# A change to a kernel

A Trainium2 kernel in Tile for eight cores. Each change is traced through the code before it is run; then its result is given, and at the end why.

## The inputs

From the reference program:

~~~python
D_MODEL = 1024
BATCH = 1
SEQ = 256
DEPTH = 2
HEAD_DIM = 64
MIX_WIDTH = D_MODEL
DIFF_WIDTH = MIX_WIDTH // 2
MOBA_WIDTH = MIX_WIDTH - DIFF_WIDTH
DIFF_HEADS = DIFF_WIDTH // (2 * HEAD_DIM)
DIFF_V_DIM = 2 * HEAD_DIM
MOBA_HEADS = MOBA_WIDTH // HEAD_DIM
PROJ_WIDTH = 3 * DIFF_WIDTH + 3 * MOBA_WIDTH
N_BIAS_HEADS = DIFF_HEADS + MOBA_HEADS
D_FF = ((8 * D_MODEL // 3 + 127) // 128) * 128
CONV_WIDTH = 3
DIFF_Q_BLOCK = 128
MOBA_BLOCK = 256
MOBA_TOPK = 3
MOBA_Q_CHUNK = 64
REL_BUCKETS = 32
REL_MAX_EXACT = REL_BUCKETS // 2
REL_MAX_DISTANCE = 1024
NORM_EPS = 1e-6
kernel_name = "hymba_diffattn_moba_convffn_trunk"
_drawn_inputs = setup_float32
def setup_float32(seed: int = 0) -> dict:
    key = jax.random.key(0)
    ks = jax.random.split(key, 14)
    f32 = jnp.float32
    nrm = lambda k, s: jax.random.normal(k, s, f32)
    resid = (2 * DEPTH) ** -0.5
    return {
        'x': nrm(ks[0], (BATCH, SEQ, D_MODEL)),
        'ln_attn_g': 1.0 + 0.02 * nrm(ks[1], (DEPTH, D_MODEL)),
        'w_in': nrm(ks[2], (DEPTH, D_MODEL, PROJ_WIDTH)) * D_MODEL ** -0.5,
        'qk_norm_g': 1.0 + 0.02 * nrm(ks[3], (DEPTH, 4, HEAD_DIM)),
        'diff_lambda': 0.1 * nrm(ks[4], (DEPTH, 4, HEAD_DIM)),
        'diff_subln_g': 1.0 + 0.02 * nrm(ks[5], (DEPTH, DIFF_V_DIM)),
        'w_out': nrm(ks[6], (DEPTH, MIX_WIDTH, D_MODEL)) * MIX_WIDTH ** -0.5 * resid,
        'ln_ffn_g': 1.0 + 0.02 * nrm(ks[7], (DEPTH, D_MODEL)),
        'w_up': nrm(ks[8], (DEPTH, D_MODEL, 2 * D_FF)) * D_MODEL ** -0.5,
        'conv_w': nrm(ks[9], (DEPTH, CONV_WIDTH, 2 * D_FF)) * CONV_WIDTH ** -0.5,
        'conv_b': 0.02 * nrm(ks[10], (DEPTH, 2 * D_FF)),
        'w_down': nrm(ks[11], (DEPTH, D_FF, D_MODEL)) * D_FF ** -0.5 * resid,
        'rel_bias': 0.5 * nrm(ks[12], (REL_BUCKETS, N_BIAS_HEADS)),
    }
def setup_float32(seed=0):
    import zlib
    import numpy as np
    out = dict(_drawn_inputs(seed))
    spreads = {}
    factors = {'ln_attn_g': 4.034,
     'qk_norm_g': 5.848,
     'diff_subln_g': 7.175,
     'ln_ffn_g': 4.862,
     'conv_b': 4.899}
    for name, (base, spread) in spreads.items():
        noise = np.random.default_rng([zlib.crc32(name.encode()), seed]).standard_normal(out[name].shape)
        drawn = base * np.exp(spread * noise) if base else spread * noise
        out[name] = __import__('jax').numpy.asarray(drawn.astype(out[name].dtype))
    for name, factor in factors.items():
        out[name] = (out[name] * factor).astype(out[name].dtype)
    return out
def setup_inputs():
    return {k: jnp.asarray(v).astype(jnp.bfloat16) for k, v in setup_float32(0).items()}
~~~

## The kernel

This version passes the check below.

~~~python
import math
import numpy as np
import ml_dtypes
import concourse.bass as bass
import concourse.tile as tile
from concourse import mybir
BF = mybir.dt.bfloat16
FP = mybir.dt.float16
F32 = mybir.dt.float32
AF = mybir.ActivationFunctionType
OP = mybir.AluOpType
AX = mybir.AxisListType
EPS = 1e-6
NEG = -1.0e30
MT = [(0, 128), (128, 128), (256, 96)]
def input_shard_spec():
    c8 = ("core_a", "core_b", "hbm")
    return {"w_out": (None, None, c8), "w_down": (None, c8, None)}
def _bucket(n):
    n = np.maximum(n, 0)
    nf = np.maximum(n, 16).astype(np.float32)
    large = 16 + (np.log(nf / np.float32(16)) / np.float32(math.log(1024 / 16)) * np.float32(16)).astype(np.int32)
    large = np.minimum(large, 31)
    return np.where(n < 16, n, large)
def _consts():
    c = np.zeros((128, 640), np.float32)
    c[:, 0:128] = np.eye(128)
    c[0:64, 128:192] = 1.0 / 64
    c[64:128, 192:256] = 1.0 / 64
    c[:, 256:384] = 1.0 / 1024
    c[:, 384:512] = 1.0 / 128
    c[:, 512:640] = np.fliplr(np.eye(128))
    e = np.zeros((33, 384), np.float32)
    for j in range(384):
        dist = 255 - j
        if dist >= 0:
            e[int(_bucket(np.array([dist]))[0]), j] = 1.0
        else:
            e[32, j] = NEG
    f = np.zeros((2, 128, 264), np.float32)
    f[0, :, 0:256] = 1.0
    f[1, :, 0:64] = 1.0
    f[1, :, 192:256] = 1.0
    f[0, :, 256], f[0, :, 257], f[0, :, 258] = 1.0, -0.5, 0.0
    f[1, :, 256], f[1, :, 257], f[1, :, 258] = 0.0, 0.0, 1.0
    return c.astype(ml_dtypes.bfloat16), e.astype(ml_dtypes.bfloat16), f.astype(ml_dtypes.bfloat16)
def kernel(tc, ins, outs):
    nc = tc.nc
    x_in, w_in, w_out, w_up, w_down = ins["x"], ins["w_in"], ins["w_out"], ins["w_up"], ins["w_down"]
    out = outs[0]
    V, A, T, G = nc.vector, nc.scalar, nc.tensor, nc.gpsimd
    np_c, np_e, np_f = _consts()
    c_dram = nc.inline_tensor(np_c, "consts_a")
    e_dram = nc.inline_tensor(np_e, "consts_e")
    f_dram = nc.inline_tensor(np_f, "consts_f")
    pid = nc.sync.partition_id()
    c4 = pid % 4
    g4 = pid // 4
    cbase = c4 * 128 + g4 * 1536
    apid = nc.scalar.partition_id()
    ac4, ag4 = apid % 4, apid // 4
    gpid = nc.gpsimd.partition_id()
    gg4 = gpid // 4
    scr = nc.dram_tensor("bias_scr", [2, 384], BF)
    LAM0 = [0.8 - 0.6 * math.exp(-0.3 * i) for i in range(2)]
    with tc.sbuf_pool(name="sb", bufs=1) as P, tc.psum_pool(name="ps", bufs=7) as PS, tc.psum_pool(name="pw", bufs=1) as PW, tc.sbuf_pool(name="wk", bufs=2) as W:
        A.preload_act_table_set("natural_log_exp_and_others")
        def ps(shape, dtype=F32):
            return PS.tile(shape, dtype, name="ps", tag="ps")
        def wt(shape, dtype, name):
            return W.tile(shape, dtype, name=name, tag=name)
        def bc(ap, axis, n):
            shp = list(ap.shape)
            if axis == 1:
                return ap.rearrange("p (o t) -> p o t", o=1).to_broadcast([shp[0], n, shp[1]])
            return ap.rearrange("p (t o) -> p t o", o=1).to_broadcast([shp[0], shp[1], n])
        D, DA, DG = nc.sync.dma_start, nc.scalar.dma_start, nc.gpsimd.dma_start
        xtok = P.tile([128, 2, 1024], BF, name="xtok")
        xsl = P.tile([128, 2, 128], BF, name="xsl")
        win = [P.tile([128, 3, 8, 128], BF, name=f"win{l}") for l in range(2)]
        wo = [P.tile([128, 8, 128], BF, name=f"wo{l}") for l in range(2)]
        wup = [P.tile([128, 8, 2, 352], BF, name=f"wup{l}") for l in range(2)]
        wdn = [P.tile([128, 3, 1024], BF, name=f"wdn{l}") for l in range(2)]
        cst = P.tile([128, 640], BF, name="cst")
        fcs = P.tile([128, 264], BF, name="fcs")
        rows = P.tile([8, 128], BF, name="rows")
        rowg = P.tile([16, 128], BF, name="rowg")
        rows2 = P.tile([6, 128], BF, name="rows2")
        lamr = P.tile([128, 2, 4, 64], BF, name="lamr")
        esel = P.tile([33, 384], BF, name="esel")
        relb = P.tile([32, 4], BF, name="relb")
        cw = P.tile([16, 352], BF, name="cw")
        cb = P.tile([128, 2, 2, 352], BF, name="cb")
        bsel = P.tile([33, 2], BF, name="bsel")
        bias = P.tile([128, 2, 256], BF, name="bias")
        ident, blk64, on1k, on128, flip = (cst[:, 128 * i:128 * i + 128] for i in range(5))
        def load_win(l, s):
            return D(out=win[l][:, s], in_=w_in[l, :, bass.ds(cbase + 512 * s, 128)].rearrange("(t p) c -> p t c", p=128))
        def load_wo(l):
            return D(out=wo[l][:], in_=w_out[l].rearrange("(t p) c -> p t c", p=128))
        def load_up(l, g, hf):
            return D(out=wup[l][:, 4 * hf:4 * hf + 4, g, :], in_=w_up[l, 512 * hf:512 * hf + 512, bass.ds(pid * 352 + 2816 * g, 352)].rearrange("(t p) c -> p t c", p=128))
        def load_dn(l, t):
            o, n = MT[t]
            return D(out=wdn[l][0:n, t, :], in_=w_down[l, o:o + n])
        V.memset(cw[:], 0.0)
        V.memset(bsel[32:33, :], 1.0)
        epsb = P.tile([128, 1], F32, name="epsb")
        V.memset(epsb[:], EPS)
        eps2 = P.tile([128, 1], F32, name="eps2")
        V.memset(eps2[:], EPS * EPS)
        epsf = P.tile([128, 128], F32, name="epsf")
        V.memset(epsf[:], EPS)
        eps8 = P.tile([128, 2, 128], BF, name="eps8")
        V.tensor_copy(eps8[:, 0, :], epsf[:])
        V.tensor_tensor(eps8[:, 1, :], epsf[:], eps8[:, 0, :], op=OP.subtract)
        one8 = P.tile([128, 128], BF, name="one8")
        V.memset(one8[:], 1.0)
        G.memset(cb[:], 0.0)
        ub = [P.tile([128, 2, 258], FP, name=f"ub{t}") for t in range(3)]
        for t in range(3):
            V.memset(ub[t][:, :, 0:2], 0.0)
        D(out=xtok[:, 0], in_=x_in[0, 0:128])
        D(out=cst[:], in_=c_dram[:, :])
        D(out=rowg[:], in_=ins["ln_attn_g"].rearrange("l (k p) -> (l k) p", p=128))
        DA(out=relb[:, 0:1], in_=ins["rel_bias"][:, bass.ds(ac4, 1)])
        DA(out=relb[:, 1:3], in_=ins["rel_bias"][:, bass.ds(ac4 * 2 + 4, 2)])
        DA(out=fcs[:], in_=f_dram[bass.ds(ag4, 1)].rearrange("o p f -> (o p) f"))
        DA(out=esel[:], in_=e_dram[:, :])
        D(out=xtok[:, 1], in_=x_in[0, 128:256])
        for s in (1, 0, 2):
            load_win(0, s)
        for d in range(2):
            DG(out=rows[:, 64 * d:64 * d + 64], in_=ins["qk_norm_g"].rearrange("l i d -> (l i) d"))
        for g in range(2):
            DG(out=cw[8 * g:8 * g + 6, :], in_=ins["conv_w"][:, :, bass.ds(gpid * 352 + 2816 * g, 352)].rearrange("l j c -> (l j) c"))
        DG(out=lamr[:], in_=ins["diff_lambda"][:, :, :].partition_broadcast(128))
        DG(out=rows2[4:6, :], in_=ins["diff_subln_g"][:, :])
        DG(out=xsl[:], in_=x_in[0, :, bass.ds(gpid * 128, 128)].rearrange("(a p) c -> p a c", p=128))
        DG(out=rows2[0:2, :], in_=ins["ln_attn_g"][:, bass.ds(gpid * 128, 128)])
        DG(out=rows2[2:4, :], in_=ins["ln_ffn_g"][:, bass.ds(gpid * 128, 128)])
        for g in range(2):
            DG(out=cb[0:1, :, g, :], in_=ins["conv_b"][:, bass.ds(gpid * 352 + 2816 * g, 352)].rearrange("(o l) c -> o l c", o=1))
        yT = [[P.tile([128, 8, 128], FP, name=f"yT{l}{a}") for a in range(2)] for l in range(2)]
        x2T = [[P.tile([128, 8, 128], BF, name=f"x2T{l}{a}") for a in range(2)] for l in range(2)]
        st2 = [[P.tile([128, 128], BF, name=f"st2{l}{a}") for a in range(2)] for l in range(2)]
        rb = [[P.tile([128, 8, 128], BF, name=f"rb{l}{a}") for a in range(2)] for l in range(2)]
        x3T = [P.tile([128, 8, 128], BF, name=f"x3T{a}") for a in range(2)]
        st3 = [P.tile([128, 128], BF, name=f"st3{a}") for a in range(2)]
        oall = [P.tile([128, 1024], BF, name=f"oall{a}") for a in range(2)]
        for t in sum(st2, []) + st3:
            G.memset(t[:], 0.0)
        stats = sum(st2, []) + st3
        shared = sum(yT, []) + sum(x2T, []) + sum(st2, []) + sum(rb, []) + x3T + st3 + oall
        idf = P.tile([128, 128], FP, name="idf")
        gA = P.tile([128, 16], F32, name="gA")
        gT = P.tile([128, 48], F32, name="gT")
        flg = P.tile([128, 8], F32, name="flg")
        fd, nh, fm = flg[:, 0:1], flg[:, 1:2], flg[:, 2:3]
        gqk = P.tile([128, 2], F32, name="gqk")
        cf = P.tile([128, 2], F32, name="cf")
        subg = P.tile([128, 2], F32, name="subg")
        dg = P.tile([128, 2, 2, 3, 3, 128], BF, name="dg")
        cwT = P.tile([128, 3, 16], F32, name="cwT")
        vmask = fcs[:, 0:256].rearrange("p (m e) -> p m e", m=2)
        kn = [P.tile([128, 256], FP, name=f"kn{l}") for l in range(2)]
        vm = [P.tile([128, 2, 2, 128], FP, name=f"vm{l}") for l in range(2)]
        xg0 = [P.tile([128, 8, 128], FP, name=f"xg0{a}") for a in range(2)]
        gate_on = {}
        def hold(name, ins_):
            gate_on[name] = ins_.ins
        def after(dma, name):
            tc.add_manual_dep(dma.ins, gate_on[name].name, mybir.DependencyInfo(mybir.DependencyClass.Sync, mybir.DependencyReason.DATA), reason="load pacing")
        with tc.collective(replica_groups=[list(range(8))], shared_outs=[t[0:8] if t in stats else t[:] for t in shared], sems=len(shared)) as cc, tc.manual_schedule(engines={mybir.EngineType.PE, mybir.EngineType.Activation, mybir.EngineType.DVE, mybir.EngineType.Pool, mybir.EngineType.SP}):
            sems = list(cc.sems)
            def exchange(dst, src, pattern, rearr=False):
                s = sems.pop(0)
                if rearr:
                    n = cc.remote_dma_broadcast_einops(dst, src, remote_sem=s, rearrange=pattern)
                else:
                    n = cc.remote_dma_broadcast_einops(dst, src, remote_sem=s, repeat=pattern)
                cc.wait_inc(s, n, acquire=[dst])
            def warm(n):
                for _ in range(n):
                    pw = PW.tile([128, 512], F32, name="pw", tag="pw")
                    T.matmul(pw[:], lhsT=ident, rhs=cst[:, 0:512], start=True, stop=True)
            def setup_bias():
                V.tensor_copy(idf[:], ident)
                tr = ps([128, 16], BF)
                T.transpose(tr[:], rowg[:], ident[0:16, 0:16])
                V.tensor_copy(gA[:], tr[:])
                V.tensor_copy(flg[:], fcs[:, 256:264])
                bt = P.tile([32, 2], F32, name="bt")
                V.tensor_scalar(bt[:], relb[:, 1:3], flg[0:32, 2:3], None, op0=OP.mult)
                for i in range(2):
                    V.scalar_tensor_tensor(bsel[0:32, i:i + 1], relb[:, 0:1], flg[0:32, 0:1], bt[:, i:i + 1], op0=OP.mult, op1=OP.add)
                bv = ps([2, 384])
                T.matmul(bv[:], lhsT=bsel[:], rhs=esel[:], start=True, stop=True)
                bvs = P.tile([2, 384], BF, name="bvs")
                V.tensor_copy(bvs[:], bv[:])
                D(out=scr[:, :], in_=bvs[:])
                s_ap = scr[:, :]
                D(out=bias[:], in_=bass.AP(s_ap.tensor, s_ap.offset, [[1, 128], [384, 2], [1, 256]]))
            def setup_qk():
                trb = ps([128, 8], BF)
                T.transpose(trb[:], rows[:], ident[0:8, 0:8])
                V.tensor_copy(gT[:, 0:8], trb[:])
                yield 0.2
                gg = P.tile([128, 4], F32, name="gg")
                for i in range(4):
                    V.scalar_tensor_tensor(gg[:, i:i + 1], gT[:, 2 * i:2 * i + 1], 0.125, gT[:, 2 * i + 1:2 * i + 2], op0=OP.mult, op1=OP.mult)
                for l in range(2):
                    V.tensor_scalar(gg[:, 2 * l + 1:2 * l + 2], gg[:, 2 * l + 1:2 * l + 2], fm, None, op0=OP.mult)
                    V.scalar_tensor_tensor(gqk[:, l:l + 1], gg[:, 2 * l:2 * l + 1], fd, gg[:, 2 * l + 1:2 * l + 2], op0=OP.mult, op1=OP.add)
            def setup_lam():
                lp = P.tile([128, 2, 2, 64], F32, name="lp")
                V.tensor_tensor(lp[:], lamr[:, :, 0::2, :], lamr[:, :, 1::2, :], op=OP.mult)
                yield 0.4
                ls = P.tile([128, 4], F32, name="ls")
                V.tensor_reduce(ls[:], lp[:].rearrange("p l i d -> p (l i) d"), axis=AX.X, op=OP.add)
                yield 0.4
                le = P.tile([128, 4], F32, name="le")
                A.activation(le[:], ls[:], AF.Exp)
                yield 0.3
                for l in range(2):
                    V.scalar_tensor_tensor(cf[:, l:l + 1], le[:, 2 * l + 1:2 * l + 2], -LAM0[l], le[:, 2 * l:2 * l + 1], op0=OP.add, op1=OP.subtract)
                    V.scalar_tensor_tensor(cf[:, l:l + 1], cf[:, l:l + 1], fd, fm, op0=OP.mult, op1=OP.add)
            def setup_out():
                trb = ps([128, 6], BF)
                T.transpose(trb[:], rows2[:], ident[0:6, 0:6])
                V.tensor_copy(gT[:, 32:38], trb[:])
                yield 0.2
                for l in range(2):
                    V.tensor_scalar(subg[:, l:l + 1], gT[:, 36 + l:37 + l], 1.0 - LAM0[l], None, op0=OP.mult)
                    V.scalar_tensor_tensor(subg[:, l:l + 1], subg[:, l:l + 1], fd, fm, op0=OP.mult, op1=OP.add)
            def setup_conv():
                for t, (o, n) in enumerate(MT):
                    tr2 = ps([128, 16], BF)
                    T.transpose(tr2[0:n, :], cw[:, o:o + n], ident[0:16, 0:16])
                    V.tensor_copy(cwT[0:n, t, :], tr2[0:n, :])
            def conv_diag(l, t):
                o, n = MT[t]
                for g in range(2):
                    for j in range(3):
                        c = 8 * g + 3 * l + j
                        V.tensor_scalar(dg[0:n, l, g, t, j, 0:n], ident[0:n, 0:n], cwT[0:n, t, c:c + 1], None, op0=OP.mult)
                    yield 0.4
            def norm_in(a):
                htok = wt([128, 1024], FP, f"htok{a}")
                ssq = wt([128, 1], F32, f"ssq{a}")
                A.activation(htok[:], xtok[:, a, :], AF.Square, accum_out=ssq[:])
                lnx = wt([128, 1], F32, f"lnx{a}")
                A.activation(lnx[:], ssq[:], AF.Ln, scale=1.0 / 1024, bias=epsb[:])
                rx = wt([128, 1], F32, f"rx{a}")
                A.activation(rx[:], lnx[:], AF.Exp, scale=-0.5)
                yield 1.8
                V.tensor_scalar(htok[:], xtok[:, a, :], rx[:], None, op0=OP.mult)
                yield 0.4
                for hf in range(2):
                    tp = ps([128, 4, 128], FP)
                    for k in range(4):
                        T.transpose(tp[:, k, :], htok[:, (4 * hf + k) * 128:(4 * hf + k + 1) * 128], idf[:])
                    V.tensor_tensor(xg0[a][:, 4 * hf:4 * hf + 4, :], tp[:], bc(gA[:, 4 * hf:4 * hf + 4], 2, 128), op=OP.mult)
                    yield 0.6
            def attn(l, a):
                nk = a + 1
                tok = slice(128 * a, 128 * a + 128)
                wi = win[l]
                xT = xg0[a] if l == 0 else x3T[a]
                pkq = ps([128, 2, 128])
                for i, s in enumerate((1, 0)):
                    for k in range(8):
                        mm = T.matmul(pkq[:, i, :], lhsT=wi[:, s, k, :], rhs=xT[:, k, :], start=k == 0, stop=k == 7)
                        if i == 0 and k == 0:
                            hold(f"attn{l}{a}", mm)
                yield 0.9
                ksq = wt([128, 2, 128], FP if l == 0 else BF, f"ksq{l}{a}")
                A.activation(ksq[:], pkq[:], AF.Square)
                pv = ps([128, 128])
                for k in range(8):
                    T.matmul(pv[:], lhsT=xT[:, k, :], rhs=wi[:, 2, k, :], start=k == 0, stop=k == 7)
                yield 0.5
                pn_ = ps([128, 2, 128])
                if l:
                    mt = ps([128, 1])
                    mm = T.matmul(mt[:], lhsT=st3[a][:], rhs=one8[:, 0:1], start=True, stop=True)
                    hold(f"stat3{a}", mm)
                    for i in range(2):
                        T.matmul(pn_[:], lhsT=eps8[:, i, :], rhs=bc(st3[a][:], 1, 2), start=i == 0, stop=False)
                T.matmul(pn_[:], lhsT=blk64, rhs=ksq[:], start=l == 0, stop=True)
                if l == 0:
                    V.tensor_tensor(vm[l][:, a], bc(pv[:], 1, 2), vmask, op=OP.mult)
                yield 0.3
                rkq = wt([128, 2, 128], F32, f"rkq{a}")
                A.activation(rkq[:], pn_[:], AF.Ln, bias=(eps2 if l else epsb)[:])
                if l:
                    rt = wt([128, 2], F32, f"rt{a}")
                    A.activation(rt[:, 0:1], mt[:], AF.Ln, bias=epsb[:])
                yield 0.6
                A.activation(rkq[:], rkq[:], AF.Exp, scale=-0.5)
                if l:
                    A.activation(rt[:, 1:2], rt[:, 0:1], AF.Exp, scale=-0.5)
                yield 0.55
                V.tensor_tensor(kn[l][:, tok], pkq[:, 0, :], rkq[:, 0, :], op=OP.mult)
                qn = wt([128, 128], FP, f"qn{a}")
                V.scalar_tensor_tensor(qn[:], pkq[:, 1, :], gqk[:, l:l + 1], rkq[:, 1, :], op0=OP.mult, op1=OP.mult)
                scs = []
                for m in range(2):
                    sc = ps([128, 128 * nk])
                    T.matmul(sc[:], lhsT=flip, rhs=bias[:, m, 128 * (1 - a):256], start=True, stop=False)
                    scs.append(sc)
                yield 0.6
                for m in range(2):
                    T.matmul(scs[m][:], lhsT=qn[64 * m:64 * m + 64, :], rhs=kn[l][64 * m:64 * m + 64, 0:128 * nk], start=False, stop=True)
                yield 0.25
                if l:
                    V.scalar_tensor_tensor(vm[l][:, a], bc(pv[:], 1, 2), rt[:, 1:2], vmask, op0=OP.mult, op1=OP.mult)
                pes, sms = [], []
                for m in range(2):
                    nmx = wt([128, 1], F32, f"nmx{m}{a}")
                    V.tensor_reduce(nmx[:], scs[m][:], axis=AX.X, op=OP.max, negate=True)
                    yield 0.3
                    pe = wt([128, 128 * nk], FP, f"pe{m}{a}")
                    sm = wt([128, 1], F32, f"sm{m}{a}")
                    A.activation(pe[:], scs[m][:], AF.Exp, bias=nmx[:], accum_out=sm[:])
                    pes.append(pe)
                    sms.append(sm)
                yield 0.35
                pts = []
                for m in range(2):
                    rec = wt([128, 1], F32, f"rec{m}{a}")
                    V.reciprocal(rec[:], sms[m][:])
                    pn = wt([128, 128 * nk], FP, f"pn{m}{a}")
                    if m == 0:
                        V.tensor_scalar(pn[:], pes[m][:], rec[:], None, op0=OP.mult)
                    else:
                        V.tensor_scalar(pn[:], pes[m][:], rec[:], cf[:, l:l + 1], op0=OP.mult, op1=OP.mult)
                    yield 0.25
                    tp = ps([128, nk, 128], FP)
                    for kt in range(nk):
                        T.transpose(tp[:, kt, :], pn[:, kt * 128:(kt + 1) * 128], idf[:])
                    pt = wt([128, nk, 128], FP, f"pt{m}{a}")
                    pts.append((pt, tp))
                for m in range(2):
                    yield 0.2
                    if m == 0:
                        V.tensor_copy(pts[m][0][:], pts[m][1][:])
                    else:
                        A.copy(pts[m][0][:], pts[m][1][:])
                yield 0.3
                py = ps([128, 128])
                for m in range(2):
                    for kt in range(nk):
                        T.matmul(py[:], lhsT=vm[l][:, kt, m, :], rhs=pts[m][0][:, kt, :], start=m + kt == 0, stop=m == 1 and kt == nk - 1)
                yield 0.3
                ysq = wt([128, 128], BF, f"ysq{a}")
                A.activation(ysq[:], py[:], AF.Square)
                yield 0.35
                pyn = ps([128, 128])
                T.matmul(pyn[:], lhsT=on128, rhs=ysq[:], start=True, stop=True)
                yield 0.2
                ry = wt([128, 128], F32, f"ry{a}")
                A.activation(ry[:], pyn[:], AF.Ln, bias=epsb[:])
                yield 0.35
                A.activation(ry[:], ry[:], AF.Exp, scale=nh)
                yield 0.4
                ys = wt([128, 128], FP, f"ys{a}")
                V.scalar_tensor_tensor(ys[:], py[:], subg[:, l:l + 1], ry[:], op0=OP.mult, op1=OP.mult)
                yield 0.3
                exchange(yT[l][a][:], ys[:], "R p f -> S p R f")
                yield 1.7
            resid = {}
            def send_x(px, gcol, xdst, sdst, key):
                xs = wt([128, 128], BF, f"xs{key[-1]}")
                V.tensor_scalar(xs[:], px[:], gT[:, gcol:gcol + 1], None, op0=OP.mult)
                sq = wt([128, 128], BF, f"sq{key[-1]}")
                A.activation(sq[:], px[:], AF.Square)
                yield 0.3
                exchange(xdst, xs[:], "R p f -> S p R f")
                pst = ps([1, 128])
                T.matmul(pst[:], lhsT=on1k[:, 0:1], rhs=sq[:], start=True, stop=True)
                yield 0.2
                srow = wt([1, 128], BF, f"srow{key[-1]}")
                V.tensor_copy(srow[:], pst[:])
                yield 0.25
                exchange(sdst, srow[:], "R p f -> S (R p) f")
                hi = P.tile([128, 128], BF, name=f"hi{key}")
                lo = P.tile([128, 128], BF, name=f"lo{key}")
                A.copy(hi[:], px[:])
                yield 0.4
                V.tensor_tensor(lo[:], px[:], hi[:], op=OP.subtract)
                resid[key] = (hi, lo)
            def proj(l, a):
                px = ps([128, 128])
                if l == 0:
                    T.matmul(px[:], lhsT=xsl[:, a, :], rhs=ident, start=True, stop=False)
                else:
                    for i in range(2):
                        T.matmul(px[:], lhsT=ident, rhs=resid[f"m{a}"][i][:], start=i == 0, stop=False)
                for h in range(8):
                    mm = T.matmul(px[:], lhsT=wo[l][:, h, :], rhs=yT[l][a][:, h, :], start=False, stop=h == 7)
                    if h == 0:
                        hold(f"proj{l}{a}", mm)
                yield 0.55
                yield from send_x(px, 34 + l, x2T[l][a][:], st2[l][a][0:8], f"p{l}{a}")
                yield 0.9
            def ffn(l, a):
                xT = x2T[l][a]
                act = wt([128, 3, 128], BF, f"act{a}")
                lo = 2 + 128 * a
                pus, pcs = [], []
                rr = wt([128, 128], F32, f"rr{a}")
                def silu(t):
                    n = MT[t][1]
                    pc = pcs[t]
                    ee = wt([128, 128], F32, f"ee{a}")
                    A.activation(ee[0:n], pc[0:n, 0, :], AF.Exp, scale=-1.0)
                    yield 0.35
                    e1 = wt([128, 128], F32, f"e1{a}")
                    V.tensor_scalar(e1[0:n], ee[0:n], 1.0e18, 1.0, op0=OP.min, op1=OP.add)
                    yield 0.2
                    A.activation(ee[0:n], e1[0:n], AF.Ln)
                    yield 0.35
                    A.activation(e1[0:n], ee[0:n], AF.Exp, scale=-1.0)
                    yield 0.35
                    ag = wt([128, 128], F32, f"ag{a}")
                    V.tensor_tensor(ag[0:n], pc[0:n, 0, :], e1[0:n], op=OP.mult)
                    V.tensor_tensor(act[0:n, t, :], pc[0:n, 1, :], ag[0:n], op=OP.mult)
                def conv(t):
                    o, n = MT[t]
                    V.tensor_tensor(ub[t][0:n, :, lo:lo + 128], pus[t][0:n], bc(rr[0:n], 1, 2), op=OP.mult)
                    yield 0.35
                    pc = ps([128, 2, 128])
                    pcs.append(pc)
                    for g in range(2):
                        T.matmul(pc[0:n, g, :], lhsT=cb[:, l, g, o:o + n], rhs=one8[:], start=True, stop=False)
                        for j in range(3):
                            T.matmul(pc[0:n, g, :], lhsT=dg[0:n, l, g, t, j, 0:n], rhs=ub[t][0:n, g, 128 * a + j:128 * a + j + 128], start=False, stop=j == 2)
                def up(t):
                    o, n = MT[t]
                    pu = ps([128, 2, 128])
                    pus.append(pu)
                    for g in range(2):
                        for k in range(8):
                            mm = T.matmul(pu[0:n, g, :], lhsT=wup[l][:, k, g, o:o + n], rhs=xT[:, k, :], start=k == 0, stop=k == 7)
                            if t == 0 and g == 0 and k == 0:
                                hold(f"ffn{l}{a}", mm)
                up(0)
                yield 0.4
                pst = ps([128, 128])
                mm = T.matmul(pst[:], lhsT=one8[:], rhs=st2[l][a][:], start=True, stop=True)
                hold(f"stat2{l}{a}", mm)
                yield 0.5
                A.activation(rr[:], pst[:], AF.Ln, bias=epsb[:])
                yield 0.4
                up(1)
                A.activation(rr[:], rr[:], AF.Exp, scale=-0.5)
                yield 0.35
                yield from conv(0)
                up(2)
                yield 0.5
                yield from conv(1)
                yield 0.1
                yield from silu(0)
                yield from conv(2)
                yield from silu(1)
                yield from silu(2)
                yield 0.35
                part = wt([128, 8, 128], BF, f"part{a}")
                for i in range(4):
                    pd = ps([128, 2, 128])
                    for m in range(2):
                        mm = 2 * i + m
                        for t, (o, n) in enumerate(MT):
                            T.matmul(pd[:, m, :], lhsT=wdn[l][0:n, t, mm * 128:(mm + 1) * 128], rhs=act[0:n, t, :], start=t == 0, stop=t == 2)
                    yield 0.35
                    if i % 2 == 0:
                        A.copy(part[:, 2 * i:2 * i + 2, :], pd[:])
                    else:
                        V.tensor_copy(part[:, 2 * i:2 * i + 2, :], pd[:])
                yield 0.4
                exchange(rb[l][a][:], part[:], "R p S f -> S p R f", rearr=True)
                yield 1.7
            def merge(l, a):
                hi, lo = resid[f"p{l}{a}"]
                pr = ps([128, 128])
                if l == 0:
                    T.matmul(pr[:], lhsT=ident, rhs=hi[:], start=True, stop=False)
                    T.matmul(pr[:], lhsT=ident, rhs=lo[:], start=False, stop=False)
                    for r in range(8):
                        mm = T.matmul(pr[:], lhsT=ident, rhs=rb[l][a][:, r, :], start=False, stop=r == 7)
                        if r == 0:
                            hold(f"merge{l}{a}", mm)
                    yield 0.55
                    yield from send_x(pr, 33, x3T[a][:], st3[a][0:8], f"m{a}")
                    yield 0.9
                else:
                    T.matmul(pr[:], lhsT=hi[:], rhs=ident, start=True, stop=False)
                    T.matmul(pr[:], lhsT=lo[:], rhs=ident, start=False, stop=False)
                    for r in range(8):
                        T.matmul(pr[:], lhsT=rb[l][a][:, r, :], rhs=ident, start=False, stop=r == 7)
                    yield 0.55
                    os_ = wt([128, 128], BF, f"os{a}")
                    V.tensor_copy(os_[:], pr[:])
                    yield 0.3
                    exchange(oall[a][:], os_[:], "R p f -> S p (R f)")
                    yield 1.7
                    D(out=out[0, 128 * a:128 * a + 128, :], in_=oall[a][:])
                    yield 0.1
            def stream(a):
                for l in range(2):
                    yield from attn(l, a)
                    yield from proj(l, a)
                    yield from ffn(l, a)
                    if l == 0 and a == 1:
                        pass
                    yield from merge(l, a)
            def need(name):
                while name not in gate_on:
                    yield 0.3
            def setup():
                yield from setup_qk()
                yield 0.3
                setup_conv()
                yield 0.2
                yield from conv_diag(0, 0)
                yield from setup_lam()
                yield from conv_diag(0, 1)
                yield from conv_diag(0, 2)
                yield from setup_out()
                yield 2.0
                for t in range(3):
                    yield from conv_diag(1, t)
            def loads():
                load_wo(0)
                for hf in range(2):
                    for g in range(2):
                        load_up(0, g, hf)
                for t in range(3):
                    load_dn(0, t)
                yield from need("stat201")
                for s in (1, 0, 2):
                    after(load_win(1, s), "stat201")
                after(load_wo(1), "stat201")
                yield from need("stat31")
                for hf in range(2):
                    for g in range(2):
                        after(load_up(1, g, hf), "stat31")
                yield from need("stat211")
                for t in range(3):
                    after(load_dn(1, t), "stat211")
            def run(*streams):
                clock = [[t0, i, s] for i, (t0, s) in enumerate(streams)]
                while clock:
                    c = min(clock)
                    try:
                        c[0] += next(c[2])
                    except StopIteration:
                        clock.remove(c)
            setup_bias()
            T_SETUP, T_LOADS, T_B = 3.0, 6.0, 5.0
            def head_stream(a):
                yield from norm_in(a)
                yield from stream(a)
            run((0.0, head_stream(0)), (T_B, head_stream(1)), (T_SETUP, setup()), (T_LOADS, loads()))
~~~

## The check

Each version is built for the chip and then run in the instruction-level simulator with its race detector on. The run must end, and the outputs must be finite and agree with the reference within bounds. A version can fail by a data race, a semaphore race, a deadlock, NaN or inf, wrong values, a read of memory that it has not written, or a refusal by the build. The simulator fills memory that was never written with NaN and refuses most reads of bytes that still belong to an earlier tile. Tile gives a tile its slot at its first write; tiles of one tag take their slots in the order in which the code first writes them, while other ready work may be reordered; a deadlock over slots is found when the kernel is built. The race detector takes semaphore waits and drains, with what follows from them, as order. Queue order serves between TensorE's matmuls and transposes, except in the row-tile case below; on another engine it does not order a compute instruction's write after an earlier compute instruction's read, whatever the distance. It also counts as data races, when nothing orders them, two engines on one PSUM bank and 32-partition quadrant, reads included; two matmuls from different row tiles of one tiling mode into one bank and quadrant; and two Pool instructions in which different Q7 cores both read or both write the same 16 partitions, the cores being counted from each operand's start partition. A wait on an engine's compute instruction covers its earlier compute instructions. Most reads of SBUF or PSUM bytes last written under another tensor's name are refused, padding included.

## Change 1, to the kernel above

~~~diff
--- before.py
+++ after.py
@@ -171,7 +171,7 @@
             gate_on[name] = ins_.ins
         def after(dma, name):
             tc.add_manual_dep(dma.ins, gate_on[name].name, mybir.DependencyInfo(mybir.DependencyClass.Sync, mybir.DependencyReason.DATA), reason="load pacing")
-        with tc.collective(replica_groups=[list(range(8))], shared_outs=[t[0:8] if t in stats else t[:] for t in shared], sems=len(shared)) as cc, tc.manual_schedule(engines={mybir.EngineType.PE, mybir.EngineType.Activation, mybir.EngineType.DVE, mybir.EngineType.Pool, mybir.EngineType.SP}):
+        with tc.collective(replica_groups=[list(range(8))], shared_outs=[t[0:8] if t in stats else t[:] for t in shared], sems=len(shared)) as cc, tc.manual_schedule(engines={mybir.EngineType.Pool, mybir.EngineType.SP}):
             sems = list(cc.sems)
             def exchange(dst, src, pattern, rearr=False):
                 s = sems.pop(0)
@@ -558,7 +558,7 @@
                     except StopIteration:
                         clock.remove(c)
             setup_bias()
-            T_SETUP, T_LOADS, T_B = 3.0, 6.0, 5.0
+            T_SETUP, T_LOADS, T_B = 3.0, 6.0, 1.2
             def head_stream(a):
                 yield from norm_in(a)
                 yield from stream(a)
~~~

### Trace

1. The hunks.
   - Hunk 1: `tc.manual_schedule(engines={...})` keeps only Pool and SP. PE, Activation and DVE lose their fixed code order and go to Tile's scheduler. This touches every matmul, PSUM tag `ps` (7 slots), the `W` tags (2 slots) and accumulation groups sharing a bank.
   - Hunk 2: `T_B` goes from 5.0 to 1.2. `head_stream(1)` is traced 1.2 behind `head_stream(0)`. This touches trace order, the `gate_on` names and the overlap of `ps` tiles. No buffer, shape or index changes.

2. Does stream 1 read anything traced before its writer? Both streams yield the same numbers in `norm_in`, `attn`, `proj`, `ffn` and `merge`, so each stream 1 segment is traced exactly 1.2 after its twin.
   - `attn(0,1)` reads `kn[l][..., 0:256]` and `vm[l][:, 0]`; stream 0 wrote `kn[l][..., 0:128]` and `vm[l][:, 0]` one lag earlier, and stream 1 itself writes the other columns of `kn[l]` before the read.
   - `ffn(0,1)` reads `ub[t]` from column 128. Columns 128 and 129 come from a=0, which writes 2..129 in the same-named segment, 1.2 earlier.
   - The halo is therefore written, under that name, before the read.

3. Do setup values still precede their readers? `gqk`, `cf`, `subg` and `dg` are read first by stream 0. Its clock against `setup()` (3.0) and `loads()` (6.0) is unchanged, and stream 1 remains later than stream 0.

4. Do the paced loads precede stream 0's reads?
   - `win[1]` follows `stat201`, traced 1.2 after `stat200` plus at most one 0.3 poll. `attn(1,0)` comes after the whole remainder of `ffn(0,0)` and `merge(0,0)`.
   - `wup[1]` follows `stat31`, 1.2 after `stat30`. `ffn(1,0)` begins after the rest of `attn(1,0)` and `proj(1,0)`.
   - `wdn[1]` follows `stat211`, about 1.5 after `stat210`. From that matmul to the `pd` loop the yields already sum past 2 by `yield from conv(1)`.
   - The shorter lag widens all three margins.

5. Can the gates form a cycle? `load_dn(1)` waits for the `stat211` matmul. That matmul needs `st2[1][1]` and one `ps` slot, not `wdn[1]`. The `pd` tiles needing `wdn[1]` are first written after it. SP stays in code order, each gate traced before its load. No cycle.

6. Can seven `ps` slots deadlock with the streams closer? What matters is a holder whose last access needs a tile not yet placed.
   - In `attn` at l=1, `pkq` needs `pn_` (through `rkq`) and `pv` needs `mt` (through `rt`): two such holders.
   - `py` needs `pyn`: one. In `ffn`, `pu` tiles wait on `rr`, hence on `pst`; `up(1)` comes after `pst`, so only `pu0` is held that way.
   - `sc0`/`sc1`, `tp`, `pc`, `px`, `pr` and `pd` free through work that needs no later tile. `px` and `pr` wait on exchanges traced earlier.
   - Two streams give at most four such holders, under seven. Code order on DVE and ACT no longer delays the others' release, so the next tile obtains a slot.

7. Do exchanges still match? Calls: `attn` 4, `proj` 8, `ffn` 4, `merge` at l=0 4, at l=1 2: 22. `shared` holds 4+4+4+4+2+2+2=22. All cores trace one order, so `sems.pop(0)` agrees, and Pool keeps that order. The body of `wait_inc` is not shown.

8. Can reordering on PE break two groups in one bank? `pc[0:n, 0, :]` starts with `cb`, then waits on `ub`; `pc[0:n, 1, :]` also starts with `cb` and is ready early. The Trainium skill's PSUM page says a first matmul clears written-bits over the whole bank and its quadrants. If group 1's start moved between group 0's start and its `dg` matmuls, group 0 would lose its bias. `pkq` is exposed too: `xg0` arrives in halves, k 0..3 then 4..7. What holds them: Tile tracks a PSUM tile by bank and gives two TensorE writes of that bank queue order, so an order edge without a semaphore. Read so, group 1's start stays behind group 0's `j == 2`. The scheduler's own lines are not shown, which leaves some doubt.

9. Do other reorderings race? Accumulating writes such as `eps8` then `blk64` into `pn_` overlap and stay ordered. The K=64 matmuls at partitions 0 and 64 go to separate tiles `scs[0]` and `scs[1]`, in separate banks. Cross-engine reads of `ps` tiles get Tile's semaphores. ACT functions in the loop are Exp, Ln, Square and copies; the skill's ScalarE page puts exp and ln in one set and treats cheap functions as filler everywhere.

10. Weighing: slots, gates, halo and exchanges close. The riskiest access is the early start of `pc[..., 1, :]` beside the open group `pc[..., 0, :]`, closed by same-bank TensorE queue order. On the chip, wrong values would be the failure if that order were not kept. The forecast is a pass.

Verdict before the run: it passes the check (chance of passing: 66 in 100).

### Result

The version passed the check.

## Why change 1 passed

A near version read memory that it had not written, or went out of bounds:

~~~text
concourse.bass_interp.WorkerFailure: Worker process crashed during simulation: 2 (exit code 1), 3 (exit code 1), 4 (exit code 1), 5 (exit code 1), 6 (exit code 1), 7 (exit code 1), 8 (exit code 1)
Worker 2 raised RuntimeError: Attempt to read data for sbuf tensor wdn1_122 (id: 15) accessed memory that's uninitialized
(The other workers' errors are in this exception's `raised`, and on stderr.)
~~~

From that version to this one:

~~~diff
--- before.py
+++ after.py
@@ -172,5 +172,5 @@
         def after(dma, name):
             tc.add_manual_dep(dma.ins, gate_on[name].name, mybir.DependencyInfo(mybir.DependencyClass.Sync, mybir.DependencyReason.DATA), reason="load pacing")
-        with tc.collective(replica_groups=[list(range(8))], shared_outs=[t[0:8] if t in stats else t[:] for t in shared], sems=len(shared)) as cc, tc.manual_schedule(engines={mybir.EngineType.PE, mybir.EngineType.Activation, mybir.EngineType.DVE, mybir.EngineType.Pool, mybir.EngineType.SP}):
+        with tc.collective(replica_groups=[list(range(8))], shared_outs=[t[0:8] if t in stats else t[:] for t in shared], sems=len(shared)) as cc, tc.manual_schedule(engines={mybir.EngineType.Pool, mybir.EngineType.SP}):
             sems = list(cc.sems)
             def exchange(dst, src, pattern, rearr=False):
@@ -559,5 +559,5 @@
                         clock.remove(c)
             setup_bias()
-            T_SETUP, T_LOADS, T_B = 3.0, 6.0, 9.0
+            T_SETUP, T_LOADS, T_B = 3.0, 6.0, 1.2
             def head_stream(a):
                 yield from norm_in(a)
~~~

Of the paced loads `wdn[1]` has the smallest margin, and that margin rests on trace order. `after(load_dn(1, t), "stat211")` is traced only once stream 1 has registered `stat211`, yet stream 0's `ffn(1,0)` also reads `wdn[1]`. Stream 0 registers `stat210`, and the yields from there to its first `pd` matmul are 1.25 through the `rr` step, 0.35 for `conv(0)`, 0.5, 0.35 for `conv(1)`, 0.1, 1.25 for `silu(0)`, 0.35 for `conv(2)`, two more `silu` at 1.25, and 0.35. They sum to 7.0.

With `T_B` at 1.2, `stat211` is registered 1.2 after `stat210`, and `need` polls every 0.3. The load is therefore traced by about 1.5, and its write precedes the read.

The near version has `T_B` 9.0 and also keeps all five engines in `tc.manual_schedule`. The kernel above keeps the same five engines and passes with `T_B` 5.0 (5.3 at most, before 7.0), so it differs from the near version in `T_B` alone, and `T_B` makes the fault. The load would be traced at 9.0 or later, after the 7.0 read, so that read has no earlier write to depend on. Its message says "sbuf tensor wdn1_122" was "uninitialized". By the same recount, `win[1]` (13.1) and `wup[1]` (10.65) still clear 9.3.

The deciding rule comes from the code, with Tile's dependency tracking: a read is ordered only after writes traced before it. Giving PE, Activation and DVE to the scheduler does not remove these dependencies.

On a chip. No chip run of this version is shown, and a pass in the simulator leaves that open.

The trace in hindsight. The forecast was right. Step 4 decided it: it compared the gated loads of `win[1]`, `wup[1]` and `wdn[1]` with stream 0's read and found that the shorter lag widens the margin. It stopped its sum at 2, which is enough for 1.5; the full sum is 7.0. 

Steps 6 and 8 rested partly on unprinted scheduler behaviour. The pass settles for this build that the seven `ps` slots do not deadlock, and that the `pc` and `pkq` groups sharing a bank gave right values in the simulator. It does not show which rule kept their order. Step 10 ranked the `pc` groups as riskiest; the near failure instead concerns the `wdn1` load handled in step 4.

To carry over. When a change moves the start offset of interleaved generator streams, sum the yields from each gate to the other stream's first read of the gated load, and check that the load is still traced before that read.
